# A change to a kernel

A Trainium2 kernel in raw Bass. Each change is traced through the code before it is run; then its result is given, and at the end why.

## The inputs

From the reference program:

~~~python
D_MODEL = 2048
BATCH = 1
SEQ = 256
DEPTH = 1
DEC_BATCH = 8
DEC_SEQ = 1
PAST_LEN = 2048
PAGE_SIZE = 128
A_HEADS = 12
A_HD = 64
A_W = A_HEADS * A_HD
BRANCHES = ((128, 1), (512, 4), (2048, 16))
MAX_WIN = max(w for w, _ in BRANCHES)
A_SCALE = A_HD ** -0.5
NUM_BUCKETS = 32
MAX_DISTANCE = MAX_WIN
POOL_WINDOWS = (2, 4, 8, 16)
POOL_G = len(POOL_WINDOWS)
POOL_W = D_MODEL - A_W
POOL_C = POOL_W // POOL_G
POOL_HIST = max(POOL_WINDOWS) - 1
IN_W = 3 * A_W + POOL_W
N_MEM = 256
X_HEADS = 4
X_HD = 128
X_W = X_HEADS * X_HD
X_SCALE = X_HD ** -0.5
N_GROUPS = 4
E_PER_GROUP = 8
N_EXPERTS = N_GROUPS * E_PER_GROUP
TOP_K = 2
D_EXPERT = 512
MOE_BLOCK = 128
EPS = 1e-6
kernel_name = "hymba_dilated_pool_hmoe_step"
~~~

The reference program's inputs, by name, type and shape:

~~~text
x_prompt: float32 [1, 256, 2048]
x_sample: float32 [8, 1, 2048]
cache_win_k: float32 [1, 8, 2048, 12, 64]
cache_win_v: float32 [1, 8, 2048, 12, 64]
state_pool: float32 [1, 8, 15, 1280]
cache_mem_k: float32 [1, 8, 256, 4, 128]
cache_mem_v: float32 [1, 8, 256, 4, 128]
mem_prompt: float32 [1, 256, 2048]
rel_bias: float32 [32, 12]
norm_mix_g: float32 [1, 2048]
w_in: float32 [1, 2048, 3584]
q_norm_g: float32 [1, 64]
k_norm_g: float32 [1, 64]
pool_w: float32 [1, 4, 320, 320]
pool_scale: float32 [1, 1280]
w_out: float32 [1, 2048, 2048]
norm_cross_g: float32 [1, 2048]
norm_mem_g: float32 [1, 2048]
w_cq: float32 [1, 2048, 512]
w_ck: float32 [1, 2048, 512]
w_cv: float32 [1, 2048, 512]
cq_norm_g: float32 [1, 128]
ck_norm_g: float32 [1, 128]
w_co: float32 [1, 512, 2048]
norm_ffn_g: float32 [1, 2048]
w_rg: float32 [1, 2048, 4]
b_rg: float32 [1, 4]
w_re: float32 [1, 2048, 32]
b_re: float32 [1, 32]
w_e_gate: float32 [1, 32, 2048, 512]
w_e_up: float32 [1, 32, 2048, 512]
w_e_down: float32 [1, 32, 512, 2048]
~~~

## The kernel

This version passes the check below. Parts that the changes do not touch are left out, as marked.

~~~python
from contextlib import ExitStack
import math
import numpy as np
import concourse.bass as bass
from concourse import mybir
F32 = mybir.dt.float32
I32 = mybir.dt.int32
U32 = mybir.dt.uint32
ALU = mybir.AluOpType
ACT = mybir.ActivationFunctionType
AX = mybir.AxisListType
P = 128
D = 2048
KT = D // P
SEQ = 256
PT = SEQ // P
NB = 8
TOK = SEQ + NB
TC = SEQ + 32
# ... lines 20 to 27 left out
WB = 2048
NM = 256
XH, XD = 4, 128
XW = XH * XD
NG, EG = 4, 8
NE = NG * EG
# ... lines 34 to 36 left out
BLK = 32
# ... lines 38 to 40 left out
BRANCHES = ((128, 1), (512, 4), (2048, 16))
# ... lines 42 to 47 left out
def bias_columns(dist):
    dist = np.asarray(dist)
    out = np.zeros((NBUCKET + 1, len(dist)), np.float32)
    for c, d in enumerate(dist):
        mult = sum(1 for w, s in BRANCHES if 0 <= d <= w and d % s == 0)
# ... lines 53 to 58 left out
DEC_ROWS = (P, 97, 96)
DEC_OFF = (0, P, P + 97)
NDEC = sum(DEC_ROWS)
# ... lines 62 to 107 left out
def hybrid_decoder_layer(nc, a):
    with ExitStack() as ctx:
# ... lines 110 to 114 left out
        xs_dram = nc.dram_tensor("moe_in", (NBLK * BLK, D), F32, kind="Internal").ap()
        ys_dram = nc.dram_tensor("moe_out", (NBLK * BLK, D), F32, kind="Internal").ap()
        ring = sb("ring", [P, 3, 8192])
        x3 = sb("x3", [P, 3, D])
        hT = sb("hT", [P, KT, TC])
# ... lines 120 to 126 left out
        psm = sb("psm", [P, 2, NDEC])
# ... lines 128 to 134 left out
        st = sb("st", [P, 152])
# ... lines 136 to 140 left out
        hmT = slot2[:, 0:KT * NM].rearrange("p (k t) -> p k t", k=KT)
# ... lines 142 to 145 left out
        qkt_flat = qkT[:].rearrange("p a h t -> p (a h t)")
        rb = psm[:, 0, 0:H]
        rbs = psm[:, 0, 16:144].rearrange("p (i h) -> p i h", i=4)
# ... lines 149 to 154 left out
        zf = z[:].rearrange("p t n -> p (t n)")
        CK, CV, IN0 = 0, 1, 2
        POOLW = IN0 + NCH
        WOUT = POOLW + 1
        CQ, CO = WOUT + 4, WOUT + 5
# ... lines 160 to 175 left out
        memr = zf[:, 0:2 * D].rearrange("p (t n) -> p t n", t=2)
# ... lines 177 to 179 left out
        xq = zf[:, 0:3 * XW].rearrange("p (t n) -> p t n", t=3)
        xqT = zf[:, 1536:1536 + XH * SEQ].rearrange("p (h t) -> p h t", h=XH)
        xsq = zf[:, 2560:2560 + XW]
        oT = slot2[:, 0:XH * TC].rearrange("p (h t) -> p h t", h=XH)
        xprb = slot2[:, 1152:2176].rearrange("p (b j) -> p b j", b=2)
        xprT = slot2[:, 2176:3200].rearrange("p (b j) -> p b j", b=2)
        xkv = [zf[:, lo:lo + 2 * XW].rearrange("p (t n) -> p t n", t=2) for lo in (3072, 4096, 5120, 7168, 8192)]
# ... lines 187 to 189 left out
        xn = zf[:, 0:3 * D].rearrange("p (t n) -> p t n", t=3)
        M0 = 3 * D
        ffn_dump = zf[:, M0 + 900:M0 + 900 + D]
# ... lines 193 to 203 left out
        const_landed, x_landed = sem("const_landed"), sem("x_landed")
        w_landed = [sem("w_landed0"), sem("w_landed1")]
        v_filled, v_freed = sem("v_filled"), sem("v_freed")
        a_filled, a_freed = sem("a_filled"), sem("a_freed")
        dve_seq = sem("dve_seq")
        squared, mean_ready, root_ready, diag_ready = sem("squared"), sem("mean_ready"), sem("root_ready"), sem("diag_ready")
        zeros_ready, pads_ready = sem("zeros_ready"), sem("pads_ready")
# ... lines 211 to 213 left out
        keys_stored, rows_stored, stored = sem("keys_stored"), sem("rows_stored"), sem("stored")
# ... lines 215 to 220 left out
        keys_used, vals_used = sem("keys_used"), sem("vals_used")
# ... lines 222 to 225 left out
        xn_ready, exp_in, exp_out = sem("xn_ready"), sem("exp_in"), sem("exp_out")
# ... lines 227 to 243 left out
        def piece_landed(eng, i):
            n = i // 2 + 1
            if i % 2 == POOLW % 2 and i >= POOLW:
                n += POOL_DMAS - 1
            eng.wait_ge(w_landed[i % 2], 16 * n)
# ... lines 249 to 257 left out
        V_PRE = V_MK + 1 + 12
        QUERIES = {4: (0, 1, 2), 5: (3, 4, 5), 6: (6, 7)}
        V_QUERY = {4: 2 * 2, 5: 2 * 5, 6: 2 * 8}
# ... lines 261 to 267 stand in the diff
                eng.wait_ge(v_filled, V_MK + i)
            elif i < POOLW:
                n = i - IN0
                eng.wait_ge(v_filled, V_PRE + n + 1 + (FLIPS if n > 1 else 0) + V_QUERY.get(n, 0))
            elif i == POOLW:
                eng.wait_ge(a_filled, A_DEC - 1)
            elif i < CQ:
                eng.wait_ge(v_filled, V_WOUT - 12 + 3 * (i - WOUT + 1))
            else:
                eng.wait_ge(v_filled, {CQ: V_CQ, CO: V_CO}[i])
# ... lines 278 to 281 left out
        def xkv_ready(eng, j):
            eng.wait_ge(xkv_landed[j % XKVB], 16 * (j // XKVB + 1))
# ... lines 284 to 287 left out
        def _(sp):
            def big(i):
                if i >= 2:
                    piece_used(sp, i - 2)
                done = w_landed[i % 2]
                if IN0 <= i < POOLW:
                    n = i - IN0
                    src = a["w_in"][0][:, 512 * n:512 * n + 512].rearrange("(p k) n -> p k n", k=KT)
                elif i == POOLW:
                    g2 = a["pool_w"][0]
                    for c in range(2):
                        sp.dma_start(pw[:, 0:8, :].rearrange("p (g c) d -> p g c d", c=2)[:, :, c],
                                     g2[:, c * P:c * P + P, :].rearrange("g p d -> p g d")).then_inc(done, 16)
                    for o in range(2):
                        sp.dma_start(pw[64 * o:64 * o + 64, 8:10, :],
                                     g2[o:PG:2, 2 * P:PC, :].rearrange("g p d -> p g d")).then_inc(done, 16)
                    return
                elif WOUT <= i < CQ:
                    n = i - WOUT
                    src = a["w_out"][0][:, 512 * n:512 * n + 512].rearrange("(k p) n -> p k n", p=P)
                elif i < CO:
                    w = {CK: "w_ck", CV: "w_cv", CQ: "w_cq"}[i]
                    src = a[w][0].rearrange("(p k) n -> p k n", k=KT)
                else:
                    src = a["w_co"][0].rearrange("(k p) n -> p k n", p=P)
                    sp.dma_start(ring[:, i % 2, :].rearrange("p (k n) -> p k n", k=XH), src).then_inc(done, 16)
# ... lines 314 to 330 stand in the diff
                sp.dma_start(gqk[:, i, :], a[g].to_broadcast([P, HD])).then_inc(const_landed, 16)
            for i, g in enumerate(("cq_norm_g", "ck_norm_g")):
# ... lines 333 to 338 stand in the diff
            sp.wait_ge(brow_stored, 16)
            sp.dma_start(hankel.rearrange("p (h j) -> p h j", h=H),
                         bass.AP(tensor=bias_dram.tensor, offset=0, ap=[[1, P], [384, H], [1, SEQ]]))\
                .then_inc(bias_landed, 16)
            big(IN0)
# ... lines 344 to 346 left out
            for i in range(IN0 + 1, IN0 + 6):
                big(i)
            sp.wait_ge(qk_normed, 3)
            for dst, src in ((a["win_k_prompt"][0, 0].rearrange("(t p) h e -> p t (h e)", p=P), z[:, 0:2, AW:2 * AW]),
                             (a["win_k_sample"][0, :, WB - 1].rearrange("b h e -> b (h e)"), z[0:NB, 2, AW:2 * AW])):
                sp.dma_start(dst, src).then_inc(keys_stored, 16)
            for i in range(IN0 + 6, POOLW + 1):
                big(i)
            piece_used(sp, POOLW - 2)
            sp.dma_start(state[0:NB * HIST, :], a["state_pool"][0].rearrange("b s n -> (b s) n")).then_inc(state_landed, 16)
            sp.wait_ge(a_freed, A_MEM + 2 * NCH)
            sp.wait_ge(v_freed, V_IN)
            for dst, src in ((a["win_v_prompt"][0, 0].rearrange("(t p) h e -> p t (h e)", p=P), z[:, 0:2, 2 * AW:3 * AW]),
                             (a["win_v_sample"][0, :, WB - 1].rearrange("b h e -> b (h e)"), z[0:NB, 2, 2 * AW:3 * AW]),
                             (a["pool_prompt"][0, 0], z[P - HIST:P, 1, 3 * AW:IN_W]),
                             (a["pool_sample"][0, :, HIST - 1], z[0:NB, 2, 3 * AW:IN_W])):
                sp.dma_start(dst, src).then_inc(rows_stored, 16)
# ... lines 364 to 369 stand in the diff
                    sp.wait_ge(mem_stored, 2 * 16)
                    sp.dma_start(mv, a["mem_v_prompt"][0, 0].rearrange("(t p) h e -> p t (h e)", p=P)).then_inc(mv_landed, 16)
                    for w, lo, n in (("w_rg", 0, NG), ("w_re", NG, NE)):
                        sp.dma_start(wr[:, :, lo:lo + n], a[w][0].rearrange("(p k) n -> p k n", k=KT)).then_inc(router_landed, 16)
                    for w, lo, n in (("b_rg", 0, NG), ("b_re", NG, NE)):
                        sp.dma_start(b36[lo:lo + n, :], a[w][0].rearrange("(n o) -> n o", o=1)).then_inc(router_landed, 16)
            def expert_weights(i, e):
                first = isinstance(i, int)
                for half in range(2):
                    if first:
# ... lines 380 to 400 left out
            for t in range(3):
                sp.wait_ge(x_final, t + 1)
                if t < 2:
                    sp.dma_start(a["y_prompt"][0, t * P:(t + 1) * P, :], x3[:, t, :]).then_inc(stored, 16)
                else:
                    sp.dma_start(a["y_sample"][:, 0], x3[0:NB, 2, :]).then_inc(stored, 16)
            sp.wait_ge(stored, 3 * 16)
            sp.wait_ge(copied, (2 * NB + 1) * 16)
            sp.wait_ge(keys_stored, 2 * 16)
            sp.wait_ge(rows_stored, 4 * 16)
# ... lines 411 to 417 stand in the diff
            def cache_copy(i):
                b, kv = i // 2, i % 2
                src = a[("cache_win_k", "cache_win_v")[kv]][0, b, 1:WB].rearrange("s h e -> (s h e)")
                dst = a[("win_k_sample", "win_v_sample")[kv]][0, b, 0:WB - 1].rearrange("s h e -> (s h e)")
                pool.dma_start(dst.rearrange("(p f) -> p f", p=96), src.rearrange("(p f) -> p f", p=96)).then_inc(copied, 16)
# ... lines 423 to 441 left out
            pool.wait_ge(a_freed, A_MEM + 2 * NCH)
            for b in range(NB):
                if b == 2:
# ... lines 445 to 448 left out
                    pool.wait_ge(a_freed, A_ATT)
                if b >= 3:
                    pool.wait_ge(vals_used, b - 2)
                window_rows(1, b, vbuf[b % 3], val_landed[b % 3])
            pool.dma_start(a["pool_sample"][0, :, 0:HIST - 1], a["state_pool"][0, :, 1:HIST]).then_inc(copied, 16)
            pool.wait_ge(a_freed, A_DEC)
# ... lines 455 to 458 left out
            for j in range(2 * NB):
# ... lines 460 to 464 left out
                if j >= XKVB:
                    if j - XKVB < NB:
                        pool.wait_ge(keys_used, NB + j - XKVB + 1)
                    else:
                        pool.wait_ge(vals_used, j - XKVB + 1)
                c = a[("cache_mem_k", "cache_mem_v")[kv]][0, b].rearrange("(t p) h e -> p t (h e)", p=P)
                pool.dma_start(xkv[j % XKVB], c).then_inc(xkv_landed[j % XKVB], 16)
# ... lines 472 to 474 left out
            pool.wait_ge(xn_ready, 3)
            pool.wait_ge(slots_ready, 1)
            for s in range(2):
                for t in range(3):
                    n = P if t < 2 else NB
                    pool.indirect_dma_start(xs_dram[:, :], bass.IndirectOffsetOnAxis(ap=slot_i[0:n, s, t:t + 1], axis=0),
                                            xn[0:n, t, :], None).then_inc(scattered, 16)
            pool.wait_ge(scattered, 6 * 16)
            def block_rows(i):
                if not isinstance(i, int):
                    pool.wait_ge(xt_filled, i)
                rows = xs_dram[0:BLK] if isinstance(i, int) else xs_dram[bass.ds(i * BLK, BLK)]
                for c in range(4):
                    pool.dma_start(xe[32 * c:32 * c + 32, :], rows[:, 512 * c:512 * c + 512]).then_inc(xe_landed, 16)
# ... lines 489 to 510 left out
        def _(pe):
            nv = na = nd = 0
            mm = nc.tensor.matmul
            def vbank():
                nonlocal nv
                if nv >= 4:
                    pe.wait_ge(v_freed, nv - 3)
                nv += 1
                return VB[(nv - 1) % 4]
            def abank():
                nonlocal na
                if na >= 4:
                    pe.wait_ge(a_freed, na - 3)
                na += 1
                return AB[(na - 1) % 4]
# ... lines 526 to 536 stand in the diff
                        for k in range(4):
                            last = mm(bk[:, P * k:P * k + P], cols[:, 4 * j + k, :], dg[:, t, :], start=True, stop=True)
                        last.then_inc(v_filled, 1)
            def project(xT, w, nk, tile, bk, filled):
                for k in range(nk):
                    last = mm(bk[:, :], xT[:, k, tile * P:tile * P + P], w[:, k, :], start=(k == 0), stop=(k == nk - 1))
                last.then_inc(filled, 1)
            def project_sample(xT, w, nk, bk, filled):
                for k in range(nk):
                    for c in range(4):
                        last = mm(bk[32 * c:32 * c + 32, 0:P], xT[:, k, SEQ:TC], w[:, k, P * c:P * c + P],
# ... lines 548 to 566 stand in the diff
                for j in range(2):
                    for t in range(2):
                        last = nc.tensor.transpose(bk[:, P * (2 * j + t):P * (2 * j + t) + P],
# ... lines 570 to 572 left out
            def query_row(rows, lo, n, b):
                bk = vbank()
                mm(bk[:, 0:n], ident[0:NB, b:b + 1].to_broadcast([NB, P]), rows[0:NB, 2, lo:lo + n], start=True, stop=True)\
                    .then_inc(v_filled, 1)
            for n in range(NCH):
# ... lines 578 to 593 left out
                if n == 1:
                    pe.wait_ge(bias_landed, 16)
                    for f in range(FLIPS):
                        mm(vbank()[:, :], flip, hankel[:, 512 * f:512 * f + 512], start=True, stop=True)\
                            .then_inc(v_filled, 1)
            def turn_scores(tiles, offs, base):
                pe.wait_ge(keys_used, NB * (base + 1))
                for hf in range(2):
# ... lines 602 to 604 left out
                    last.then_inc(v_filled, 1)
            def turn_probs(tiles, offs, base):
                for hf in range(2):
                    pe.wait_ge(s_probs, 2 * base + hf + 1)
                    bk = abank()
                    for t, n in enumerate(tiles):
# ... lines 611 to 619 left out
                            last = nc.tensor.transpose(bk[:, P * (2 * j + t):P * (2 * j + t) + P],
                                                       z[:, t, s * AW + P * (pair + j):s * AW + P * (pair + j) + P], ident[:])
                    last.then_inc(a_filled, 1)
# ... lines 623 to 631 stand in the diff
                        turn(s - 1)
                    if s >= 2:
                        value(s - 2)
            probs_seen = 0
            turned = {}
            def score_win(h):
                r = slice(64 * (h % 2), 64 * (h % 2) + 64)
                bk = vbank()
                mm(bk[:, 0:P], qkT[r, 0, h // 2, 0:P], qkT[r, 1, h // 2, 0:P], start=True, stop=True)
                mm(bk[:, P:3 * P], qkT[r, 0, h // 2, P:SEQ], qkT[r, 1, h // 2, :], start=True, stop=True)\
                    .then_inc(v_filled, 1)
# ... lines 643 to 648 left out
            def value_win(h):
                pe.wait_ge(a_freed, turned[h])
# ... lines 651 to 685 left out
            def values_of(b, tiles, widths, buf, banks):
# ... lines 687 to 691 left out
                if i < 3:
                    last.then_inc(vals_used, 1)
                else:
                    last.then_inc(v_filled, len(banks))
            def own_heads(masked_rows, ktiles):
                pe.wait_ge(v_freed, nv)
                bk = abank()
                for k in range(ktiles):
                    last = mm(bk[:, 4 * k:4 * k + 4], masked_rows[:, P * k:P * k + P], sel[:], start=True, stop=True)
                    if k == 0:
                        last.then_inc(vals_used, 1)
# ... lines 703 to 709 left out
            pe.wait_ge(a_freed, A_ATT + 2)
            for b in range(NB):
# ... lines 712 to 718 left out
                if b == 3:
                    pe.wait_ge(a_freed, na)
# ... lines 721 to 726 left out
            all_emptied()
            for i in range(WOUT, WOUT + 4):
                piece_landed(pe, i)
# ... lines 730 to 736 stand in the diff
            project_sample(hT, wk(CQ), KT, abank(), a_filled)
            project(hT, wk(CQ), KT, 1, vbank(), v_filled)
            pe.wait_ge(xq_normed, 3)
            for pair in range(2):
                bk = abank()
                for j in range(2):
                    for t in range(2):
                        last = nc.tensor.transpose(bk[:, P * (2 * j + t):P * (2 * j + t) + P],
                                                   xq[:, t, P * (2 * pair + j):P * (2 * pair + j) + P], ident[:])
                last.then_inc(a_filled, 1)
            all_emptied()
            def score_mem(h):
                bk = vbank()
                for t in range(2):
                    last = mm(bk[:, NM * t:NM * t + NM], xqT[:, h, P * t:P * t + P], mkT[:, h, :], start=True, stop=True)
                last.then_inc(v_filled, 1)
            def turn_mem(h):
                bk = abank()
                for m in range(2):
                    for t in range(2):
                        last = nc.tensor.transpose(bk[:, SEQ * m + P * t:SEQ * m + P * t + P],
                                                   xprb[:, h % 2, NM * t + P * m:NM * t + P * m + P], ident[:])
                last.then_inc(a_filled, 1)
                turned[h] = na
            def value_mem(h):
                if h == 0:
                    pe.wait_ge(mv_landed, 16)
                pe.wait_ge(a_freed, turned[h])
                bk = abank()
                for m in range(2):
                    last = mm(bk[:, 0:SEQ], mv[:, m, XD * h:XD * h + XD], xprT[:, h % 2, SEQ * m:SEQ * m + SEQ],
# ... lines 768 to 776 stand in the diff
                if b % 4 == 0:
                    banks = [vbank()]
                xkv_ready(pe, NB + b)
                values_of(b, (P, P), ((0, XW),), xkv[(NB + b) % XKVB], banks)
# ... lines 781 to 794 stand in the diff
            for k in range(KT):
                last = mm(bk[0:36, 0:TOK], wr[:, k, :], hT[:, k, 0:TOK], start=(k == 0), stop=(k == KT - 1))
            last.then_inc(v_filled, 1)
            pe.wait_ge(v_freed, nv)
            bk = vbank()
# ... lines 800 to 802 left out
            last.then_inc(v_filled, 1)
            pe.wait_ge(pairs_ready, 1)
            bk = vbank()
            pairs, before = rt[:, 0:96], rt[:, 96:224]
            mm(bk[:, 0:128], ones, before, start=True, stop=False)
            mm(bk[:, 0:96], tri[:], pairs, start=False, stop=True).then_inc(v_filled, 1)
            pe.wait_ge(over_cols_ready, 1)
            bk = vbank()
            mm(bk[:, 0:NE], ones[0:NE, :], rt[0:NE, 224:256], start=True, stop=True).then_inc(v_filled, 1)
            all_emptied()
            def expert(i):
                first = isinstance(i, int)
# ... lines 815 to 854 left out
        def _(act):
            na = nroot = nsq = 0
            def filled():
                nonlocal na
                na += 1
                act.wait_ge(a_filled, na)
                return AB[(na - 1) % 4]
            def freed(ins):
                ins.then_inc(a_freed, 1)
            def norm_squares(rows, tiles, dump, col):
                nonlocal nroot, nsq
                for t in range(tiles):
                    if t:
                        act.wait_ge(squared, nsq)
                    nsq += 1
                    nc.scalar.activation(dump, rows[:, t, :], ACT.Square, accum_out=st[:, col + t:col + t + 1])\
                        .then_inc(squared, 1)
                roots(st[:, col + 3:col + 3 + tiles], st[:, col + 6:col + 6 + tiles])
            def roots(src, dst):
                nonlocal nroot
                nroot += 1
                act.wait_ge(mean_ready, nroot)
                nc.scalar.activation(dst, src, ACT.Sqrt).then_inc(root_ready, 1)
            def head_squares(rows, t, n, width, dump, heads):
                nonlocal nsq
                nsq += 1
                nc.scalar.activation(dump[0:n, 0:width], rows[0:n, t, 0:width], ACT.Square).then_inc(squared, 1)
# ... lines 882 to 888 left out
            act.wait_ge(x_landed, 32)
            act.wait_ge(squared, nsq)
            norm_squares(x3, 3, norm_dump, 0)
            freed(nc.scalar.copy(mk[:, 0, :], filled()[:, :]))
            act.wait_ge(a_freed, na)
            act.wait_ge(v_freed, V_MK)
# ... lines 895 to 901 left out
            for n in range(NCH):
                if n == 3:
                    act.wait_ge(a_freed, na)
                    act.wait_ge(v_freed, V_PRE + 3 + FLIPS)
# ... lines 906 to 916 left out
            def sample_exps(base, width):
                for hf in range(2):
                    act.wait_ge(s_biased, 2 * base + hf + 1)
                    nc.scalar.activation(psm[:, hf, 0:width], psm[:, hf, 0:width], ACT.Exp, bias=st[:, 112 + hf:113 + hf],
                                         accum_out=st[:, 114 + hf:115 + hf]).then_inc(s_exped, 1)
            sample_exps(0, NDEC)
            heads_done = 0
            def attend(nh, parts, probs, turn, value):
                nonlocal heads_done
                for s in range(nh + 2):
                    if s < nh:
# ... lines 928 to 930 left out
                        for j, (lo, hi) in enumerate(parts):
                            last = nc.scalar.activation(probs[:, s % 2, lo:hi], probs[:, s % 2, lo:hi], ACT.Exp,
                                                        bias=st[:, 96 + q + j:97 + q + j],
                                                        accum_out=st[:, 104 + q + j:105 + q + j])
# ... lines 935 to 948 left out
            def probs_back(tiles):
                for hf in range(2):
                    bk = filled()
                    for t, n in enumerate(tiles):
                        last = nc.scalar.copy(s_in[0:n, t, hf, :], bk[0:n, P * t:P * t + P])
                    freed(last)
            def sample_out(dst, kts, hf):
                bk = filled()
                freed(nc.scalar.copy(dst[:, 0:kts, SEQ + 4 * hf:SEQ + 4 * hf + 4],
# ... lines 958 to 961 left out
            for kt in range(10):
                pool_map(kt)
# ... lines 964 to 972 stand in the diff
            act.wait_ge(v_freed, V_CQ)
            for t in range(3):
                if t:
                    act.wait_ge(xq_normed, t)
                head_squares(xq, t, P if t < 2 else NB, XW, xsq, XH)
            act.wait_ge(xq_normed, 3)
            for pair in range(2):
# ... lines 980 to 991 stand in the diff
            nc.scalar.activation(rt[:, 1312:1315], rt[:, 1312:1315], ACT.Exp).then_inc(exp_out, 1)
            def expert(i):
                first = isinstance(i, int)
# ... lines 995 to 999 left out
                if not first:
# ... lines 1001 to 1003 left out
                rows = ys_dram[0:BLK] if first else ys_dram[bass.ds(i * BLK, BLK)]
                for c in range(4):
                    act.dma_start(rows[:, 512 * c:512 * c + 512], yo[32 * c:32 * c + 32, :]).then_inc(y_stored, 16)
# ... lines 1007 to 1014 left out
        def _(dve):
            nv = nseq = nroot = nsq = 0
            V = nc.vector
            def filled():
                nonlocal nv
                nv += 1
                dve.wait_ge(v_filled, nv)
                return VB[(nv - 1) % 4]
            def link(ins):
                nonlocal nseq
                nseq += 1
                ins.then_inc(dve_seq, 1)
                dve.wait_ge(dve_seq, nseq)
            def mean_root(sums, mean, root, inv, n):
                nonlocal nroot
                V.tensor_scalar(mean, sums, 1.0 / n, EPS, ALU.mult, ALU.add).then_inc(mean_ready, 1)
# ... lines 1031 to 1046 stand in the diff
                        V.tensor_tensor(dst[:, 4 * j:4 * j + 4, P * t:P * t + n], src,
                                        gT[:, gain, 4 * j:4 * j + 4].unsqueeze(2).to_broadcast([P, 4, n]), ALU.mult)\
                            .then_inc(v_freed, 1)
            def head_norm(rows, t, n, heads, width, squares, gain, done):
                nonlocal nsq
                nsq += 1
                dve.wait_ge(squared, nsq)
                sm, mean, root, inv = (st[0:n, c:c + heads] for c in (128, 32, 64, 128))
                link(V.tensor_reduce(sm, squares[0:n, 0:heads * width].rearrange("p (h e) -> p h e", h=heads), AX.X, ALU.add))
                mean_root(sm, mean, root, inv, width)
                r3 = rows[0:n, t, 0:heads * width].rearrange("p (h e) -> p h e", h=heads)
                link(V.tensor_tensor(r3, r3, inv.unsqueeze(2).to_broadcast([n, heads, width]), ALU.mult))
                gs = [gain[0:n, g, :].unsqueeze(1) for g in (range(2) if heads == 2 * H else done[1])]
# ... lines 1060 to 1064 left out
            def sample_scores(buf, b, tiles, widths, heads_of, width):
                hf, i = b // 4, b % 4
                rows = buf[b % len(buf)]
                for (lo, n) in widths:
                    src = rows[:, :, lo:lo + n]
                    V.tensor_tensor(src, src, filled()[:, 0:n].unsqueeze(1).to_broadcast([P, tiles, n]), ALU.mult)\
                        .then_inc(v_freed, 1)
                dve.wait_ge(v_freed, nv)
                V.tensor_reduce(s_in[:, 0:tiles, hf, 32 * i:32 * i + heads_of],
                                rows.rearrange("p t (h e) -> p t h e", e=width), AX.X, ALU.add).then_inc(keys_used, 1)
            def sample_softmax(base, width, scale, rows):
                for hf in range(2):
                    bk = filled()
                    if rows is not None:
                        V.scalar_tensor_tensor(out=psm[:, hf, 0:width], in0=bk[:, 0:width], scalar=scale, in1=rows,
                                               op0=ALU.mult, op1=ALU.add).then_inc(v_freed, 1)
                    else:
                        V.tensor_scalar(psm[:, hf, 0:width], bk[:, 0:width], scale, None, ALU.mult).then_inc(v_freed, 1)
# ... lines 1083 to 1094 stand in the diff
            link(V.memset(rbs[32:33].rearrange("p i h -> p (i h)"), 1.0))
            dve.nop().then_inc(zeros_ready, 1)
# ... lines 1097 to 1105 stand in the diff
            for t in range(2):
                head_norm(mk, t, P, XH, XD, msq, gxx, (mk_normed, (1,)))
            V.tensor_copy(mv[:, 1, :], filled()[:, :]).then_inc(v_freed, 1)
# ... lines 1109 to 1115 stand in the diff
            V.memset(kbuf[1][96:P, 1:3], 0.0).then_inc(pads_ready, 1)
            for i in range(NCH):
                queries = iter(QUERIES.get(i, ()))
                def next_scores():
                    for b in queries:
                        key_ready(dve, b)
                        sample_scores(kbuf, b, 3, ((0, 512), (512, 256)), H, HD)
# ... lines 1123 to 1127 left out
                V.tensor_copy(z[:, 1, 512 * i:512 * i + 512], filled()[:, :]).then_inc(v_freed, 1)
                next_scores()
                for n in range(FLIPS if i == 1 else 0):
                    V.tensor_copy(bias_flat[:, 512 * n:512 * n + 512], filled()[:, :]).then_inc(v_freed, 1)
                if i == 2:
                    dve.wait_ge(v_freed, nv)
                    dve.wait_ge(a_freed, A_MEM + 2 * 3)
                    for t in range(3):
                        head_norm(z, t, P if t < 2 else NB, 2 * H, HD, sq, gqk, (qk_normed, None))
            assert nv == V_IN
# ... lines 1138 to 1143 stand in the diff
                for s in range(nh + 1):
                    if s < nh:
                        bk = filled()
                        if s >= 2:
                            dve.wait_ge(a_freed, a_before + turn_job(s - 2) + 1)
                        enter(s, bk)
                        dve.wait_ge(v_freed, nv)
                        q = 4 * (s % 2)
                        for j, (lo, hi) in enumerate(parts):
                            last = V.tensor_reduce(st[:, 116 + j:117 + j], probs[:, s % 2, lo:hi], AX.X, ALU.max)
                        link(last)
                        V.tensor_scalar(st[:, 96 + q:98 + q], st[:, 116:118], -1.0, None, ALU.mult).then_inc(biased, 1)
# ... lines 1156 to 1167 left out
            def enter_win(h, bk):
                V.scalar_tensor_tensor(out=prb[:, h % 2, 0:P], in0=bk[:, 0:P], scalar=HD ** -0.5, in1=bias[:, h, P:SEQ],
                                       op0=ALU.mult, op1=ALU.add)
                V.scalar_tensor_tensor(out=prb[:, h % 2, P:3 * P], in0=bk[:, P:3 * P], scalar=HD ** -0.5, in1=bias[:, h, :],
                                       op0=ALU.mult, op1=ALU.add).then_inc(v_freed, 1)
            dve.wait_ge(keys_stored, 2 * 16)
            dve.wait_ge(a_freed, A_QKT)
            attend(H, ((0, P), (P, 3 * P)), prb, enter_win, A_QKT)
            def sample_mask(widths, out, m, a_before):
                for hf in range(2):
                    if hf:
                        dve.wait_ge(a_freed, a_before + 1)
                    for j, (lo, n) in enumerate(widths):
                        last = V.tensor_tensor(out[:, lo:lo + n], filled()[:, 0:n], m[:, lo:lo + n], ALU.mult)
# ... lines 1182 to 1203 stand in the diff
            for t in range(3):
                head_norm(xq, t, P if t < 2 else NB, XH, XD, xsq, gxx, (xq_normed, (0,)))
# ... lines 1206 to 1227 stand in the diff
            L36 = R(260, 36)
            pen, le, eq, c1, oh1, oh2 = R(370, 4), R(384, NE), R(480, NE), R(576, NE), R(672, NE), R(768, NE)
            lg2, ohg, m1, m2, cm = R(1300, 4), R(864, 4), R(880, 1), R(884, 1), R(888, 1)
# ... lines 1231 to 1233 left out
            base = moec[:, NE:2 * NE].unsqueeze(1).to_broadcast([P, 3, NE])
# ... lines 1235 to 1242 left out
            dve.nop().then_inc(v_freed, 1)
# ... lines 1244 to 1275 left out
            TT(before[:, 3 * NE:4 * NE], before[:, 2 * NE:3 * NE], pairs[:, 2, :], ALU.add).then_inc(pairs_ready, 1)
# ... lines 1277 to 1289 left out
            V.tensor_scalar(rt[0:NE, 224:256], tri[0:NE, 0:NE], cm[0:NE, 0, :], None, ALU.mult).then_inc(over_cols_ready, 1)
# ... lines 1291 to 1310 left out
            dve.nop().then_inc(v_freed, 2)
            dve.nop().then_inc(slots_ready, 1)
            def expert(i):
                first = isinstance(i, int)
# ... lines 1315 to 1317 left out
                V.tensor_tensor(XT.rearrange("p j (c s) -> p j c s", c=4), pb[0][:, :].rearrange("p (j c s) -> p j c s", j=4, c=4),
                                gT[:, 3, :].rearrange("p (c j) -> p j c", j=4).unsqueeze(3).to_broadcast([P, 4, 4, 32]),
                                ALU.mult).then_inc(xt_ready, 1)
                dve.wait_ge(gate_exp, i + 1)
                V.tensor_scalar(gd, ge, 1.0, None, ALU.add).then_inc(hid_seq, 1)
# ... lines 1323 to 1325 left out
                V.tensor_tensor(gd, pb[1][:, 0:P], gr, ALU.mult).then_inc(hid_seq, 1)
                dve.wait_ge(hid_seq, 3 * i + 3)
                V.tensor_tensor(hid, pb[1][:, P:2 * P], gd, ALU.mult).then_inc(hid_ready, 1)
# ... lines 1329 to 1369 left out
~~~

## The check

Each version is built for the chip and then run in the instruction-level simulator with its race detector on. The run must end, and the outputs must be finite and agree with the reference within bounds. A version can fail by a data race, a semaphore race, a deadlock, NaN or inf, wrong values, a read of memory that it has not written, or a refusal by the build. The simulator fills memory that was never written with NaN and refuses most reads of bytes that still belong to an earlier tile. The race detector takes semaphore waits and drains, with what follows from them, as order. Queue order serves between TensorE's matmuls and transposes, except in the row-tile case below; on another engine it does not order a compute instruction's write after an earlier compute instruction's read, whatever the distance. It also counts as data races, when nothing orders them, two engines on one PSUM bank and 32-partition quadrant, reads included; two matmuls from different row tiles of one tiling mode into one bank and quadrant; and two Pool instructions in which different Q7 cores both read or both write the same 16 partitions, the cores being counted from each operand's start partition. A wait on an engine's compute instruction covers its earlier compute instructions. Most reads of SBUF or PSUM bytes last written under another tensor's name are refused, padding included.

## Change 1, to the kernel above

~~~diff
--- before.py
+++ after.py
@@ -261,7 +261,9 @@
         V_IN = V_PRE + NCH + FLIPS + 2 * NB
         V_WOUT = V_IN + 2 + H + 4 + 12
         V_CQ = V_WOUT + 12 + 1
-        V_CO = V_CQ + XH + NB + 2 + 2 + 12
+        V_XP = V_CQ + XH
+        V_XR = V_XP + 8 + NB + 2 + 8
+        V_CO = V_XR + 2 + 4
         N_CONST = 22
         def piece_used(eng, i):
             if i < IN0:
@@ -314,17 +316,14 @@
                     return
                 sp.dma_start(wk(i), src).then_inc(done, 16)
             sp.dma_start(memr, a["mem_prompt"][0].rearrange("(t p) n -> p t n", p=P)).then_inc(mem_landed, 16)
-            sp.dma_start(x3[:, 0:2, :], a["x_prompt"][0].rearrange("(t p) n -> p t n", p=P)).then_inc(x_landed, 16)
-            sp.wait_ge(zeros_ready, 1)
-            sp.dma_start(x3[0:NB, 2, :], a["x_sample"][:, 0]).then_inc(x_landed, 16)
             for dst, src in ((ident[:], cc("ident")), (rb[0:NBUCKET], a["rel_bias"]),
                              (ohp[0:33], cc("ohp", 33)), (ohs[0:33], cc("ohs", 33)),
                              (tri[:], cc("tri")), (flip, cc("flip")), (moec[:], cc("moe")),
                              (poolsc[:].rearrange("p a g b -> p (a g b)"), cc("pools")), (sel[:], cc("sel"))):
                 sp.dma_start(dst, src).then_inc(const_landed, 16)
+            sp.wait_ge(zeros_ready, 1)
             for i in range(4):
                 sp.dma_start(rbs[0:NBUCKET, i, 0:H], a["rel_bias"]).then_inc(const_landed, 16)
-            big(0)
             for i, g in enumerate(("norm_mix_g", "norm_mem_g", "norm_cross_g", "norm_ffn_g")):
                 sp.dma_start(gT[:, i, :], a[g][0].rearrange("(p k) -> p k", k=KT)).then_inc(const_landed, 16)
             for i, g in enumerate(("q_norm_g", "k_norm_g")):
@@ -333,6 +332,10 @@
                 sp.dma_start(gxx[:, i, :], a[g].to_broadcast([P, XD])).then_inc(const_landed, 16)
             with nc.allow_non_contiguous_dma(reason="1280 scale values, one per partition"):
                 sp.dma_start(psc[:], a["pool_scale"][0].rearrange("(k p) -> p k", p=P)).then_inc(const_landed, 16)
+            big(0)
+            sp.dma_start(x3[:, 0:2, :], a["x_prompt"][0].rearrange("(t p) n -> p t n", p=P)).then_inc(x_landed, 16)
+            sp.wait_ge(zeros_ready, 2)
+            sp.dma_start(x3[0:NB, 2, :], a["x_sample"][:, 0]).then_inc(x_landed, 16)
             big(1)
             sp.wait_ge(v_freed, 2)
             sp.dma_start(bias_dram[:, :], brow[0:H, :]).then_inc(brow_stored, 16)
@@ -364,6 +367,7 @@
             sp.wait_ge(keys_stored, 2 * 16)
             sp.wait_ge(a_freed, A_QKT)
             sp.dma_start(poolc, cc("pool")).then_inc(poolc_landed, 16)
+            sp.wait_ge(rows_stored, 4 * 16)
             for i in range(WOUT, CO + 1):
                 big(i)
                 if i == WOUT + 2:
@@ -411,7 +415,7 @@
             sp.wait_ge(mem_stored, 2 * 16)
         @block.gpsimd
         def _(pool):
-            pool.wait_ge(zeros_ready, 2)
+            pool.wait_ge(zeros_ready, 3)
             piece_used(pool, CK)
             pool.dma_start(xs_dram.rearrange("(p r) n -> p (r n)", p=P).rearrange("p (r n) -> p r n", n=512),
                            zero_row.unsqueeze(1).to_broadcast([P, NBLK * BLK // P * D // 512, 512])).then_inc(xs_zeroed, 16)
@@ -526,11 +530,11 @@
             def all_emptied():
                 pe.wait_ge(v_freed, nv)
                 pe.wait_ge(a_freed, na)
-            def norm_turn(rows, tiles):
+            def norm_turn(rows, first, end):
                 nonlocal nd
                 nd += 1
                 pe.wait_ge(diag_ready, nd)
-                for t in range(tiles):
+                for t in range(first, end):
                     cols = rows[:, t, :].rearrange("p (m k) -> p k m", k=KT)
                     for j in range(4):
                         bk = vbank()
@@ -548,19 +552,19 @@
                                   start=(k == 0), stop=(k == nk - 1))
                 last.then_inc(filled, 1)
             pe.wait_ge(const_landed, 16 * N_CONST)
-            pe.wait_ge(zeros_ready, 2)
+            pe.wait_ge(zeros_ready, 3)
             bk = vbank()
             mm(bk[0:H, 0:384], rb[0:33], ohp[0:33, :], start=True, stop=True).then_inc(v_filled, 1)
             bk = vbank()
             mm(bk[:, 0:NDEC], rbs[0:33].rearrange("p i h -> p (i h)"), ohs[0:33, :], start=True, stop=True)\
                 .then_inc(v_filled, 1)
-            norm_turn(memr, 2)
+            norm_turn(memr, 0, 2)
             all_emptied()
             for i in (CK, CV):
                 piece_landed(pe, i)
                 project(hmT, wk(i), KT, 0, abank(), a_filled)
                 project(hmT, wk(i), KT, 1, vbank(), v_filled)
-            norm_turn(x3, 3)
+            norm_turn(x3, 0, 3)
             pe.wait_ge(mk_normed, 2)
             for pair in range(2):
                 bk = abank()
@@ -623,9 +627,10 @@
             all_emptied()
             def attend(nh, score, turn, value):
                 nonlocal probs_seen
+                score(0)
                 for s in range(nh + 2):
-                    if s < nh:
-                        score(s)
+                    if s + 1 < nh:
+                        score(s + 1)
                     if 1 <= s <= nh:
                         probs_seen += 1
                         pe.wait_ge(probs_ready, probs_seen)
@@ -730,7 +735,7 @@
                 project(mixT, wk(i), KT, 0, vbank(), v_filled)
                 project(mixT, wk(i), KT, 1, vbank(), v_filled)
                 project_sample(mixT, wk(i), KT, vbank(), v_filled)
-            norm_turn(x3, 3)
+            norm_turn(x3, 0, 3)
             all_emptied()
             piece_landed(pe, CQ)
             project(hT, wk(CQ), KT, 0, abank(), a_filled)
@@ -768,9 +773,15 @@
                               start=(m == 0), stop=(m == 1))
                 last.then_inc(a_filled, 1)
             attend(XH, score_mem, turn_mem, value_mem)
-            for b in range(NB):
-                query_row(xq, 0, XW, b)
+            pe.wait_ge(a_freed, na)
+            piece_landed(pe, CO)
+            wo = ring[:, CO % 2, :].rearrange("p (k n) -> p k n", k=XH)
+            for n in range(4):
+                for t in range(2):
+                    project(oT, wo[:, :, 512 * n:512 * n + 512], XH, t, vbank(), v_filled)
+                    query_row(xq, 0, XW, 2 * n + t)
             turn_scores((P, P), (0, P), 1)
+            norm_turn(x3, 0, 2)
             turn_probs((P, P), (0, P), 1)
             pe.wait_ge(a_freed, na)
             for b in range(NB):
@@ -781,14 +792,9 @@
                 if b % 4 == 3:
                     own_heads(xmasked, XH)
             all_emptied()
-            piece_landed(pe, CO)
-            wo = ring[:, CO % 2, :].rearrange("p (k n) -> p k n", k=XH)
             for n in range(4):
-                w = wo[:, :, 512 * n:512 * n + 512]
-                project(oT, w, XH, 0, vbank(), v_filled)
-                project(oT, w, XH, 1, vbank(), v_filled)
-                project_sample(oT, w, XH, vbank(), v_filled)
-            norm_turn(x3, 3)
+                project_sample(oT, wo[:, :, 512 * n:512 * n + 512], XH, vbank(), v_filled)
+            norm_turn(x3, 2, 3)
             all_emptied()
             pe.wait_ge(router_landed, 4 * 16)
             bk = vbank()
@@ -964,9 +970,17 @@
                 if kt == 1:
                     sample_out(mixT, H // 2, 0)
             sample_out(mixT, H // 2, 1)
-            act.wait_ge(v_freed, V_WOUT)
-            norm_squares(x3, 3, zf[:, 0:D], 0)
-            act.wait_ge(squared, nsq)
+            def chunk_squares(n, tiles):
+                nonlocal nsq
+                act.wait_ge(squared, nsq)
+                for t in tiles:
+                    nsq += 1
+                    nc.scalar.activation(qkt_flat[:, 512 * t:512 * t + 512], x3[:, t, 512 * n:512 * n + 512], ACT.Square,
+                                         accum_out=st[:, 12 + 4 * t + n:13 + 4 * t + n]).then_inc(squared, 1)
+            for n in range(4):
+                act.wait_ge(v_freed, V_WOUT - 12 + 3 * (n + 1))
+                chunk_squares(n, range(3))
+            roots(st[:, 3:6], st[:, 6:9])
             freed(nc.scalar.copy(xq[:, 0, :], filled()[:, :]))
             sample_rows(xq, filled(), 0)
             act.wait_ge(a_freed, na)
@@ -980,12 +994,18 @@
                 freed(nc.scalar.copy(xqT[:, 2 * pair:2 * pair + 2, :].rearrange("p j t -> p (j t)"), filled()[:, :]))
             attend(XH, ((0, NM), (NM, 2 * NM)), xprb, lambda h: freed(nc.scalar.copy(xprT[:, h % 2, :], filled()[:, :])),
                    lambda h: freed(nc.scalar.copy(oT[:, h, 0:SEQ], filled()[:, 0:SEQ])))
+            for n in range(4):
+                act.wait_ge(v_freed, V_XP + 4 * n + 3)
+                chunk_squares(n, range(2))
             sample_exps(1, NM)
+            roots(st[:, 3:5], st[:, 6:8])
             probs_back((P, P))
             for hf in range(2):
                 sample_out(oT, XH, hf)
-            act.wait_ge(v_freed, V_CO)
-            norm_squares(x3, 3, ffn_dump, 0)
+            for n in range(4):
+                act.wait_ge(v_freed, V_XR + 2 + n + 1)
+                chunk_squares(n, range(2, 3))
+            roots(st[:, 5:6], st[:, 8:9])
             act.wait_ge(exp_in, 1)
             nc.scalar.activation(rt[:, 1300:1312], rt[:, 1300:1312], ACT.Exp).then_inc(exp_out, 1)
             act.wait_ge(exp_in, 2)
@@ -1031,16 +1051,19 @@
                 nroot += 1
                 dve.wait_ge(root_ready, nroot)
                 link(V.reciprocal(inv, root))
-            def norm_scales(tiles, col=0):
+            def norm_scales(first, end, col=0, chunks=1):
                 nonlocal nsq
-                nsq += tiles
+                nsq += (end - first) * chunks
                 dve.wait_ge(squared, nsq)
-                mean_root(*(st[:, col + c:col + c + tiles] for c in (0, 3, 6, 9)), D)
-                for t in range(tiles):
+                if chunks > 1:
+                    link(V.tensor_reduce(st[:, first:end], st[:, 12 + 4 * first:12 + 4 * end].rearrange("p (t n) -> p t n", n=4),
+                                         AX.X, ALU.add))
+                mean_root(*(st[:, col + c + first:col + c + end] for c in (0, 3, 6, 9)), D)
+                for t in range(first, end):
                     last = V.tensor_scalar(dg[:, t, :], ident[:], st[:, col + 9 + t:col + 10 + t], None, ALU.mult)
                 last.then_inc(diag_ready, 1)
-            def norm_rows(tiles, gain, dst):
-                for t in range(tiles):
+            def norm_rows(first, end, gain, dst):
+                for t in range(first, end):
                     for j in range(4):
                         n = P if t < 2 else 32
                         src = filled()[:, :].rearrange("p (k m) -> p k m", k=4)[:, :, 0:n]
@@ -1083,12 +1106,13 @@
                     dve.wait_ge(v_freed, nv)
                     link(V.tensor_reduce(st[:, 120:121], psm[:, hf, 0:width], AX.X, ALU.max))
                     V.tensor_scalar(st[:, 112 + hf:113 + hf], st[:, 120:121], -1.0, None, ALU.mult).then_inc(s_biased, 1)
+            def sample_probs(base, width):
                 for hf in range(2):
                     dve.wait_ge(s_exped, 2 * base + hf + 1)
                     link(V.reciprocal(st[:, 122 + hf:123 + hf], st[:, 114 + hf:115 + hf]))
                     V.tensor_scalar(psm[:, hf, 0:width], psm[:, hf, 0:width], st[:, 122 + hf:123 + hf], None, ALU.mult)\
                         .then_inc(s_probs, 1)
-            V.memset(rbs[0:32].rearrange("p i h -> p (i h)"), 0.0)
+            V.memset(rbs[0:32].rearrange("p i h -> p (i h)"), 0.0).then_inc(zeros_ready, 1)
             V.memset(x3[:, 2, :], 0.0).then_inc(zeros_ready, 1)
             V.memset(s_in[:].rearrange("p a b c -> p (a b c)"), 0.0)
             V.memset(rb[32:33], 1.0)
@@ -1097,9 +1121,9 @@
             dve.wait_ge(const_landed, 16 * N_CONST)
             V.tensor_copy(brow[0:H, :], filled()[0:H, 0:384]).then_inc(v_freed, 1)
             V.tensor_copy(biasS, filled()[:, 0:NDEC]).then_inc(v_freed, 1)
-            norm_scales(2, 12)
-            norm_rows(2, 1, hmT)
-            norm_scales(3)
+            norm_scales(0, 2, 12)
+            norm_rows(0, 2, 1, hmT)
+            norm_scales(0, 3)
             V.tensor_copy(mk[:, 1, :], filled()[:, :]).then_inc(v_freed, 1)
             assert nv == V_MK
             dve.wait_ge(v_freed, nv)
@@ -1109,7 +1133,7 @@
             dve.wait_ge(v_freed, nv)
             dve.wait_ge(a_freed, 2)
             dve.nop().then_inc(mk_normed, 1)
-            norm_rows(3, 0, hT)
+            norm_rows(0, 3, 0, hT)
             assert nv == V_PRE
             piece_used(dve, CV)
             V.memset(kbuf[0][96:P, 1:3], 0.0)
@@ -1138,6 +1162,7 @@
             dve.wait_ge(keys_used, NB)
             V.memset(mixT[:, :, TOK:TC], 0.0)
             sample_softmax(0, NDEC, HD ** -0.5, biasS)
+            sample_probs(0, NDEC)
             heads_done = 0
             def attend(nh, parts, probs, enter, a_before):
                 nonlocal heads_done
@@ -1182,22 +1207,24 @@
                         last.then_inc(v_freed, 1)
             dve.wait_ge(mask_landed, 16)
             sample_mask(((0, 512), (512, 256)), masked, mask, A_SEL - 1)
-            def add_rows(n, p_rows):
+            def add_prompt(n, t):
                 c = slice(512 * n, 512 * n + 512)
-                for t in range(2):
-                    V.tensor_tensor(x3[:, t, c], filled()[:, :], x3[:, t, c], ALU.add).then_inc(v_freed, 1)
+                V.tensor_tensor(x3[:, t, c], filled()[:, :], x3[:, t, c], ALU.add).then_inc(v_freed, 1)
+            def add_sample(n):
                 bk = filled()
                 for j in range(4):
                     d = x3[0:NB, 2, 512 * n + P * j:512 * n + P * j + P]
                     last = V.tensor_tensor(d, bk[32 * j:32 * j + NB, 0:P], d, ALU.add)
                 last.then_inc(v_freed, 1)
             for n in range(4):
-                add_rows(n, None)
+                add_prompt(n, 0)
+                add_prompt(n, 1)
+                add_sample(n)
             dve.wait_ge(v_freed, nv)
             assert nv == V_WOUT
             V.memset(oT[:, :, TOK:TC], 0.0)
-            norm_scales(3)
-            norm_rows(3, 2, hT)
+            norm_scales(0, 3, chunks=4)
+            norm_rows(0, 3, 2, hT)
             V.tensor_copy(xq[:, 1, :], filled()[:, :]).then_inc(v_freed, 1)
             assert nv == V_CQ
             dve.wait_ge(v_freed, nv)
@@ -1206,22 +1233,32 @@
             attend(XH, ((0, NM), (NM, 2 * NM)), xprb,
                    lambda h, bk: V.tensor_scalar(xprb[:, h % 2, :], bk[:, :], XD ** -0.5, None, ALU.mult).then_inc(v_freed, 1),
                    A_XQT)
-            for b in range(NB):
-                xkv_ready(dve, b)
-                sample_scores(xkv, b, 2, ((0, XW),), XH, XD)
+            for n in range(4):
+                for t in range(2):
+                    add_prompt(n, t)
+                    xkv_ready(dve, 2 * n + t)
+                    sample_scores(xkv, 2 * n + t, 2, ((0, XW),), XH, XD)
             sample_softmax(1, NM, XD ** -0.5, None)
+            norm_scales(0, 2, chunks=4)
+            sample_probs(1, NM)
+            norm_rows(0, 2, 3, hT)
+            assert nv == V_XR
             dve.wait_ge(mask_landed, 32)
             sample_mask(((0, XW),), xmasked, xmask, A_XQT + 2 * XH + 2)
+            def expert_rows(t):
+                V.tensor_scalar(xn[:, t, :].rearrange("p (k m) -> p k m", k=KT), x3[:, t, :].rearrange("p (m k) -> p k m", k=KT),
+                                st[:, 9 + t:10 + t], None, ALU.mult).then_inc(xn_ready, 1)
+            dve.wait_ge(vals_used, 2 * NB)
+            expert_rows(0)
+            expert_rows(1)
             for n in range(4):
-                add_rows(n, None)
+                add_sample(n)
             dve.wait_ge(v_freed, nv)
             assert nv == V_CO
-            norm_scales(3)
-            norm_rows(3, 3, hT)
+            norm_scales(2, 3, chunks=4)
+            norm_rows(2, 3, 3, hT)
             V.memset(ones, 1.0)
-            for t in range(3):
-                V.tensor_scalar(xn[:, t, :].rearrange("p (k m) -> p k m", k=KT), x3[:, t, :].rearrange("p (m k) -> p k m", k=KT),
-                                st[:, 9 + t:10 + t], None, ALU.mult).then_inc(xn_ready, 1)
+            expert_rows(2)
             dve.wait_ge(router_landed, 4 * 16)
             V.tensor_scalar(LT, filled()[0:36, 0:TOK], b36, None, ALU.add).then_inc(v_freed, 1)
             R = lambda lo, n: rt[:, lo:lo + 3 * n].rearrange("p (t n) -> p t n", t=3)
~~~

### Trace

**Step 1. Hunks in order.**
- Constants: V_XP and V_XR are new, and V_CO is rebuilt. They index `v_filled`/`v_freed`.
- SP start: the x3 loads and `big(0)` move after the constants. The waits are now `zeros_ready` 1 (rbs) and 2 (x3).
- SP: `rows_stored` 64 is waited before WOUT.
- Pool and PE: `zeros_ready` goes from 2 to 3.
- PE `norm_turn(rows, first, end)` takes a tile range.
- PE `attend`: scores are issued one head ahead.
- PE tail: CO prompt projections are interleaved with query rows. `norm_turn(x3,0,2)` sits before `turn_probs`, and the sample projection and `norm_turn(x3,2,3)` come last.
- ACT: `chunk_squares` dumps into `qkt_flat[0:1536]`, with sums in st 12..23. Roots are split.
- DVE: chunked `norm_scales`, ranged `norm_rows`, separate `sample_probs`, a third zeros increment, split adds, and early `expert_rows`.

**Step 2. Start-up.** SP waits `zeros_ready` 1 and then writes `rbs[0:NBUCKET, i, 0:H]`. The increment is on the memset of `rbs[0:32]`, so the zero fill precedes the DMA. The x3 sample load waits for 2, which is on the x3 memset. The nop now brings 3, behind the `link` on the last memset, and Pool and PE wait for 3. All increments come from DVE in order, so each value has one meaning. ACT reads x3 after `x_landed` 32, which is both DMAs. The const count is 9+4+4+2+2+1 = 22, equal to N_CONST. `big(0)` has no `piece_used` wait, so moving it cannot block. DVE depends on nothing from SP before its third increment.

**Step 3. `rows_stored` wait.** The four stores that fill it are issued earlier on SP, and their own waits stand before them. Their completion needs no WOUT piece. No cycle arises. It also orders later overwrites of z columns 1536 and up behind the stores, through `piece_landed`.

**Step 4. Score-ahead.** Could PE hold DVE up for ever? For H heads, PE issues score 0, score 1, then (s=1) score 2, turn 0, then (s=2) score 3, turn 1, value 0. DVE at s=2 waits for the ACT copy of turn 0, which stands behind score 2 only. Score 4 needs score 0 freed, and DVE frees that with no turn at all. In general score(s+1) needs score(s-3) freed, which depends on turn(s-5), issued long before. At the last trips no score remains (`s + 1 < nh`). The A-bank order (turn, value) is unaltered, so `turn_job` holds. Score writes only its V bank, and `vbank` waits for the free of that bank. No bank is shared with a reader.

**Step 5. V counts.** After the four mem scores V_XP holds. PE then fills, for each n, project t=0, query 2n, project t=1, query 2n+1, which is 16 in all. `turn_scores` adds 2 and `norm_turn(x3,0,2)` adds 8: 26 = 8+8+2+8, which is V_XR. The values add 2 (one bank per half) and the sample projections 4, giving V_CO. `norm_turn(x3,2,3)` adds 4. The total from V_XP to the router is 36. Before the change it was 8+2+2+12+12 = 36, so the bank rotation for the router is kept. DVE consumes add, score, add, score, then 2 softmax, 8 rows, 2 masks, 4 adds, 4 rows: the same order.

**Step 6. Early CO projection.** It reads `oT[:, k, 0:256]`. ACT wrote it in four value copies, and `pe.wait_ge(a_freed, na)` covers them. Columns 256..263 are written later by `sample_out`, are disjoint, and are read only after `all_emptied`. `piece_landed(pe, CO)`: SP needs WOUT+3 used, which is long past. Ring reuse after CO is set by V_CO, and the last sample projection is exactly that fill.

**Step 7. Cycle across the softmax.** PE holds `norm_turn` before `turn_probs`, and its 8 banks exceed 4. DVE issues `s_biased` twice, then waits for `squared`. ACT squares need `v_freed` ≥ V_XP+4n+3. Within group n the add for t=1 is position 4n+3, so both tiles' columns are final, and n=3 gives V_XP+15. ACT then runs `sample_exps` (`s_biased` is available), then `roots`, which meets DVE's `mean_ready`. DVE writes dg, runs `sample_probs` on `s_exped`, then empties banks in `norm_rows`. PE proceeds past bank 4 and reaches `turn_probs`. No wait closes on itself.

**Step 8. `squared`, roots and st.** The first chunked norm has ACT 4×3 = 12 and DVE (3-0)*4 = 12. The second has 8 and 8, the third 4 and 4. Sums go to 12+4t+n, and DVE reduces `st[:, 12:24]`, `12:20`, `20:24` into 0:3, 0:2, 2:3. The mean/root columns are 3:5→6:8 and 5:6→8:9 on both engines. The `link` after the reduce orders the read of the sums. Head-norm columns start at 32, so 12..23 are free. Reuse of st 12..19 by ACT follows `v_freed` counts far beyond DVE's reduce. Every tile-2 row was zeroed, so the full-partition read is finite.

**Step 9. Dump region.** `qkt_flat` is 3072 wide, and three tiles use 0..1536. Chunks rewrite it after `act.wait_ge(squared, nsq)`, and tiles inside one chunk use separate 512-column ranges. The window scores that read qkT precede `v_freed` V_WOUT-9. Whether another name shares these columns stands in left-out lines, and no printed line shows one.

**Step 10. x3, dg and hT.** PE's read of x3 tiles 0 and 1 follows `diag_ready` 4, behind the DVE adds, the diagonal being last. `add_sample` touches tile 2 only. dg tiles 0 and 1 were last read by the cross norm turn, all consumed. hT columns 0..255 are rewritten after the CQ projections, since DVE has consumed later PE fills. The sample columns 256..287 are written before `all_emptied`, which precedes the router matmul. `diag_ready` counts to 5 on both sides.

**Step 11. Early `expert_rows`.** xn tiles 0 and 1 cover zf 0..4095: xq, xqT, xsq and `xkv[0]` (3072..4095). Could a value matmul still read `xkv[0]`? Each half gives three increments from `i < 3` and one from `own_heads` at k==0, so 8 per pass and 16 after both. The sixteenth comes after the b=7 value matmuls. The Trainium skill's page "TensorE: Matmul & The Clock Gate" says MATMULs complete in program order, so all value reads are over. Only k=1..3 of the last `own_heads` may still run, reading xmasked, whose address is left out. Known tenants fill 0..4095 completely, while 6144..7167 is left bare by the xkv list, so nothing printed puts it under xn. The sixteenth increment needs mask hf=1, which stands before the wait on DVE, and ACT's first `sample_out`, so it is reachable. Landed loads were waited by PE through `xkv_ready`. `expert_rows(2)` writes 4096..6143 after V_CO.

**Step 12. Refill of xkv.** Pool waits keys NB+j-4 for j=5..12. DVE raises them one per score, now between adds. The projections interleaved with them wait only on V-bank frees, so progress continues. `turn_scores` waits for 16, reached after b=7.

**Step 13. Operands.** `add_prompt` has one PSUM and one SBUF input, the reduce is SBUF fp32 over the free axis, and ACT Square with an accumulator is used as before. All are legal. `ffn_dump` is no longer written by printed lines.

**Step 14. Weighing.** No fault was followed to an end. The riskiest new access is the early xn write over `xkv[0]`, closed by `dve.wait_ge(vals_used, 2 * NB)`. Next is the qkT dump, whose neighbours are partly unseen. The forecast is a pass.

Verdict before the run: it passes the check (chance of passing: 84 in 100).

### Result

The version passed the check.

## Why change 1 passed

A near version failed with a data race:

~~~text
RaceCondition: Single-core race (core 0)
WRITE(psm) without proper synchronization with prior op WRITE(psm) which is DVE instruction #1, but this WRITE is only synchronized with DVE instructions through #0. The current op is SDMA packets on HWDGE queue of SP (qSPDynamicHW) engines 0,1,2,3,4,5,6,7,8,9,10,11,12,13,14,15 (#10 on engine 0).
Prior Instruction I-3541 : DVE Memset out=[dt.float32@psm_set+16:[[642, 32], [1, 128]]] mode=Const constant=0 
[cut]
~~~

From that version to this one:

~~~diff
--- before.py
+++ after.py
@@ -322,4 +322,5 @@
                              (poolsc[:].rearrange("p a g b -> p (a g b)"), cc("pools")), (sel[:], cc("sel"))):
                 sp.dma_start(dst, src).then_inc(const_landed, 16)
+            sp.wait_ge(zeros_ready, 1)
             for i in range(4):
                 sp.dma_start(rbs[0:NBUCKET, i, 0:H], a["rel_bias"]).then_inc(const_landed, 16)
@@ -333,4 +334,7 @@
                 sp.dma_start(psc[:], a["pool_scale"][0].rearrange("(k p) -> p k", p=P)).then_inc(const_landed, 16)
             big(0)
+            sp.dma_start(x3[:, 0:2, :], a["x_prompt"][0].rearrange("(t p) n -> p t n", p=P)).then_inc(x_landed, 16)
+            sp.wait_ge(zeros_ready, 2)
+            sp.dma_start(x3[0:NB, 2, :], a["x_sample"][:, 0]).then_inc(x_landed, 16)
             big(1)
             sp.wait_ge(v_freed, 2)
@@ -412,5 +416,5 @@
         @block.gpsimd
         def _(pool):
-            pool.wait_ge(zeros_ready, 2)
+            pool.wait_ge(zeros_ready, 3)
             piece_used(pool, CK)
             pool.dma_start(xs_dram.rearrange("(p r) n -> p (r n)", p=P).rearrange("p (r n) -> p r n", n=512),
@@ -549,5 +553,5 @@
                 last.then_inc(filled, 1)
             pe.wait_ge(const_landed, 16 * N_CONST)
-            pe.wait_ge(zeros_ready, 2)
+            pe.wait_ge(zeros_ready, 3)
             bk = vbank()
             mm(bk[0:H, 0:384], rb[0:33], ohp[0:33, :], start=True, stop=True).then_inc(v_filled, 1)
@@ -1109,5 +1113,5 @@
                     V.tensor_scalar(psm[:, hf, 0:width], psm[:, hf, 0:width], st[:, 122 + hf:123 + hf], None, ALU.mult)\
                         .then_inc(s_probs, 1)
-            V.memset(rbs[0:32].rearrange("p i h -> p (i h)"), 0.0)
+            V.memset(rbs[0:32].rearrange("p i h -> p (i h)"), 0.0).then_inc(zeros_ready, 1)
             V.memset(x3[:, 2, :], 0.0).then_inc(zeros_ready, 1)
             V.memset(s_in[:].rearrange("p a b c -> p (a b c)"), 0.0)
~~~

The change could most easily break at start-up. DVE zeroes `rbs[0:32]`, then SP's DMA writes `rbs[0:NBUCKET, i, 0:H]` over part of it.

In the kernel before the change, SP ran `sp.wait_ge(zeros_ready, 1)` ahead of the x3 sample load, and the constant loads came later. That increment sat on the x3 memset, the one after the rbs memset. By the check's rule, a wait on an engine's compute instruction covers its earlier compute instructions, so the rbs memset was covered. Moving the x3 loads behind the constants takes that protection away.

This version restores it with `sp.wait_ge(zeros_ready, 1)` directly before the rbs loop and `.then_inc(zeros_ready, 1)` on the rbs memset.

The near version lacks both. The other differing lines raise the last `zeros_ready` waits to 3 and add the x3 loads, with their wait of 2, after `big(0)`; they stand after the rbs DMAs or on other engines, so they do not order this pair. Its message names a DMA on SP's queue and a DVE Memset at `psm_set+16`, 32 partitions by 128 elements. That is `rbs = psm[:, 0, 16:144]` on rows 0 to 31. The message reports the DMA as synchronized with DVE only through #0, while the memset is #1. Without order, the zero fill could also land over loaded bias rows; that loss is not run.

The deciding rule is the check's: semaphore waits and drains, with what follows from them, give order. The later reorderings rest on their counts, such as V_XR = V_XP + 26.

On a chip. No chip run of this version is shown, and a pass in the simulator leaves that open.

The trace in hindsight. The forecast was right. Step 2 decided it: it paired the wait of 1 with the rbs memset, the pair the near version's message names. Recounted: 22 constants; 36 V fills from V_XP to the router's first fill; 12, 8 and 4 squares; `diag_ready` 5; `vals_used` 16.

Step 8 leaves out that the memory norm, `norm_scales(0, 2, 12)`, used st columns within 12 to 22 earlier; its work is long over by the first chunk.

Step 9 left open whether another name shares the `qkt_flat` dump, and step 11 left open the address of xmasked. Both rested on left-out lines; the pass shows the checker found no conflict there. Step 14 ranked the xn write as the riskiest, while the near run points at start-up.

To carry over. When a DMA with a semaphore wait is moved later on a queue, check which following DMAs relied on that wait, and put a wait on an increment that covers the memset ahead of the first of them that overwrites it.
